# A change to a kernel

A Trainium2 kernel in raw Bass. Each change is traced through the code before it is run; then its result is given, and at the end why.

## The inputs

From the reference program:

~~~python
D_MODEL = 1024
BATCH = 1
SEQ = 1024
DEPTH = 2
GRID_W = 64
CTX_LEN = 256
HEAD_DIM = 64
ROPE_THETA = 10000.0
ROPE_PAIRS_PER_AXIS = HEAD_DIM // 4
QBLOCK = 128
WINDOW = 128
A_HEADS = 8
A_KV_HEADS = 2
B_HEADS = 4
B_V_DIM = 2 * HEAD_DIM
C_HEADS = 8
C_KV_HEADS = 2
N_BRANCHES = 3
A_WIDTH = A_HEADS * HEAD_DIM
B_WIDTH = B_HEADS * B_V_DIM
C_WIDTH = C_HEADS * HEAD_DIM
Q_SIZES = (A_HEADS * HEAD_DIM, B_HEADS * 2 * HEAD_DIM, C_HEADS * HEAD_DIM, N_BRANCHES * D_MODEL)
KV_SIZES = (A_KV_HEADS * HEAD_DIM, A_KV_HEADS * HEAD_DIM, B_HEADS * 2 * HEAD_DIM, B_HEADS * B_V_DIM,
            C_KV_HEADS * HEAD_DIM, C_KV_HEADS * HEAD_DIM)
Q_COLS = sum(Q_SIZES)
IN_COLS = Q_COLS + sum(KV_SIZES)
N_GROUPS = 4
EXPERTS_PER_GROUP = 8
N_EXPERTS = N_GROUPS * EXPERTS_PER_GROUP
TOP_K = 2
EXPERT_HIDDEN = D_MODEL // 2
N_MOD = 6
EPS = 1e-6
NEG_INF = -1e30
kernel_name = "hybrid_diffusion_backbone_ctx_prefix"
~~~

The reference program's inputs, by name, type and shape:

~~~text
x: float32 [1, 1024, 1024]
c: float32 [1, 1024]
ctx: float32 [1, 256, 1024]
c_ctx: float32 [1024]
w_ada: float32 [2, 1024, 6144]
b_ada: float32 [2, 6144]
w_in: float32 [2, 1024, 6144]
a_qnorm: float32 [2, 64]
a_knorm: float32 [2, 64]
b_qnorm: float32 [2, 64]
b_knorm: float32 [2, 64]
c_qnorm: float32 [2, 64]
c_knorm: float32 [2, 64]
lambda_q1: float32 [2, 64]
lambda_k1: float32 [2, 64]
lambda_q2: float32 [2, 64]
lambda_k2: float32 [2, 64]
b_subln: float32 [2, 128]
c_sink: float32 [2, 8]
w_branch_a: float32 [2, 512, 1024]
w_branch_b: float32 [2, 512, 1024]
w_branch_c: float32 [2, 512, 1024]
w_out: float32 [2, 1024, 1024]
w_router_group: float32 [2, 1024, 4]
w_router_expert: float32 [2, 1024, 32]
w_exp_gate: float32 [2, 32, 1024, 512]
w_exp_up: float32 [2, 32, 1024, 512]
w_exp_down: float32 [2, 32, 512, 1024]
~~~

## The kernel

This version passes the check below. Parts that the changes do not touch are left out, as marked.

~~~python
from collections import namedtuple
from contextlib import ExitStack
import math
import numpy as np
import concourse.bass as bass
from concourse import mybir
P = 128
F32 = mybir.dt.float32
F32R = mybir.dt.float32r
BF16 = mybir.dt.bfloat16
I32 = mybir.dt.int32
U32 = mybir.dt.uint32
# ... lines 13 to 16 left out
DEPTH, D, SEQ, CTX = 2, 1024, 1024, 256
# ... lines 18 to 31 left out
NG, EG, NE, EH = 4, 8, 32, 512
# ... lines 33 to 35 left out
    def __init__(self, sem, slots=0, unit=1):
        self.sem, self.slots, self.unit = sem, slots, unit
    def done(self, g):
        return (g + (1 + self.slots)) * self.unit
# ... lines 40 to 43 left out
def later(g, lag):
    return not isinstance(g, int) or g >= lag
# ... lines 46 to 77 left out
def stage_modulation(nc, io, scr):
    GROUPS, STRIPS, RING = DEPTH * N_MOD * D // 2048, 4, 12
    with Stage(nc, "modulation") as st:
# ... lines 81 to 85 left out
        acc = [st.ps(f"mod_acc{b}", [P, 512]) for b in range(2)]
# ... lines 87 to 95 left out
        with nc.Block() as block:
# ... lines 97 to 124 left out
            def _(pe):
                pe.wait_ge(silu.sem, silu.done(0))
                for g in range(GROUPS):
                    if later(g, 2):
                        pe.wait_ge(add.sem, add.done((g - 2) * STRIPS + STRIPS - 1))
                    for k in range(KD):
                        i = g * KD + k
                        pe.wait_ge(w_in[i % RING].sem, w_in[i % RING].done(i // RING))
                        for j in range(STRIPS):
                            m = pe.matmul(acc[g % 2][32 * j:32 * j + 2, :], sT[:, k, :],
# ... lines 135 to 137 left out
            def _(dve):
                dve.wait_ge(b_in.sem, b_in.done(GROUPS * STRIPS - 1))
                for g in range(GROUPS):
# ... lines 141 to 143 left out
                    for j in range(STRIPS):
                        q = slice(32 * j, 32 * j + 2)
                        dve.tensor_tensor(row[g % 2][q, :], acc[g % 2][q, :], bias[q, g, :], ALU.add
# ... lines 147 to 161 left out
def project_heads(nc, io, scr, l, nq, st, inner, ident, hT):
# ... lines 163 to 189 left out
    acc = [st.ps(f"proj_acc{b}", [P, 512], inner) for b in range(4)]
# ... lines 191 to 223 left out
    def exists(p):
        return not isinstance(p, int) or 0 <= p <= 5
# ... lines 226 to 231 left out
    def table_of(kind, p, s, which, n):
        row = min(tile_of(p, s), NL)
        if isinstance(kind, int):
            tb = table[:, kind, row, which, :]
        else:
            tb = table[:, ds(kind, 1), row, which, :].rearrange("p o d -> p (o d)")
        return tb.unsqueeze(1).to_broadcast([P, n, HD])
    w_in = io["w_heads"][l].rearrange("(k p) n -> p k n", p=P)
    with nc.Block() as block:
        @block.sync
        def _(sp):
# ... lines 243 to 284 left out
            def body(p):
                for s in range(steps(p)):
# ... lines 287 to 297 left out
                    if s in (3, 6) and exists(p + 1):
                        load(p + 1, s // 6)
                    q, r = lagged(p, s - 3)
                    if exists(q):
# ... lines 302 to 310 left out
        def _(act):
            def split(p, hf):
# ... lines 313 to 315 left out
                act.copy(w_split[hf][:, 0, :, :], w_raw[hf][:, :, :]).then_inc(w_hi.sem, 1)
            def stage_heads(p, s):
# ... lines 318 to 321 left out
                act.copy(staged[b][:, :, :], turn[b][:, :].rearrange("p (h n) -> p h n", h=4)).then_inc(ev.sem, 1)
            def round_heads(p, s):
# ... lines 324 to 327 left out
                act.copy(halves[b][:, :, 0, :], turned[b][:, :].rearrange("p (h d) -> p h d", h=4)
# ... lines 329 to 336 left out
            def norm_hi(t):
                act.wait_ge(ntr.sem, ntr.done(t))
                act.copy(hT[:, 0, :, t * P:(t + 1) * P], acc_h[:, :].rearrange("p (k n) -> p k n", k=KD)
                         ).then_inc(nhi.sem, 1)
            def body(p):
                for s in range(steps(p)):
# ... lines 343 to 350 left out
                    if s == steps(p) // 2 + 2 and exists(p + 1):
                        split(p + 1, 0)
                    q, r = lagged(p, s - 2)
                    lag = exists(q) and not is_value(q, r)
                    if is_value(p, s):
# ... lines 356 to 363 left out
                        act.copy(v_staged[b][:, :], acc[s % 4][:, 0:HALF]).then_inc(v_ev.sem, 1)
# ... lines 365 to 368 left out
                    act.activation(square[b][:, :], acc[s % 4][:, 0:HALF], ACT.Square).then_inc(sq.sem, 1)
# ... lines 370 to 372 left out
                    if exists(q1):
# ... lines 374 to 382 left out
        def _(dve):
# ... lines 384 to 415 left out
            def body(p):
                for s in range(steps(p)):
# ... lines 418 to 425 left out
                    if s == steps(p) // 2 + 2 and exists(p + 1):
# ... lines 427 to 438 left out
                    if exists(q):
# ... lines 440 to 445 left out
                    dve.tensor_tensor(normed[b][:, :].rearrange("p (h d) -> p h d", h=4),
                                      acc[s % 4][:, 0:HALF].rearrange("p (h d) -> p h d", h=4),
# ... lines 448 to 464 left out
        def _(pool):
# ... lines 466 to 475 left out
            def body(p):
                for s in range(steps(p)):
# ... lines 478 to 494 left out
                    if exists(q):
# ... lines 496 to 507 left out
        def _(pe):
            def transposes(p, s):
                g, b = first(p) + s, s % 2
                pe.wait_ge(hl.sem, hl.done(g))
                pe.wait_ge(hh.sem, hh.done(g))
                if later(g, 2):
                    pe.wait_ge(ev.sem, ev.done(g - 2))
                for h in range(4):
                    m = pe.transpose(turn[b][:, h * P:(h + 1) * P],
                                     halves[b][:, h, :, :].rearrange("p c d -> p (c d)").bitcast(F32), ident[:, :])
                m.then_inc(tr.sem, 1)
# ... lines 519 to 525 left out
            def body(p):
                for s in range(steps(p)):
# ... lines 528 to 540 left out
                    for i, (a, c) in enumerate(((0, 0), (0, 1), (1, 0))):
                        for k in range(KD):
                            m = pe.matmul(acc[s % 4][:, 0:HALF], hT[:, a, k, t * P:(t + 1) * P],
# ... lines 544 to 547 left out
                    if exists(q) and not is_value(q, r):
# ... lines 549 to 570 left out
Attention = namedtuple("Attention", "sync_first sync sync_last tensor scalar vector gpsimd qk pv yd last y_out")
AttentionBuffers = namedtuple("AttentionBuffers", "const_in ident keys queries values probs probsT out stat scores acc "
                              "halves halves_out")
def attend_gqa(nc, io, scr, l, nq, st, shared, banded, first=None, before_it=None):
    q_slot, k_slot, v_col, y_col = (16, SLOT_CK, P, 2 * 512) if banded else (0, SLOT_AK, 0, 0)
    NS = 2 * nq
    tag = "c" if banded else "a"
    ident, keys, queries, values, probs, probsT, out, stat, scores, acc, halves, halves_out = (
        shared.ident, shared.keys, shared.queries, shared.values, shared.probs, shared.probsT, shared.out,
        shared.stat, shared.scores, shared.acc, shared.halves, shared.halves_out)
    k_in, q_in, v_in, y_out = ([st.dma(f"{tag}_{n}{b}") for b in range(2)] for n in (
        "keys_loaded", "queries_loaded", "values_loaded", "out_stored"))
    qk, mx, nb, ex, tr, ca, cv, pv, hc, tb, sm, rc, yd = (st.event(f"{tag}_{n}") for n in (
# ... lines 584 to 594 left out
    steps = [Step(s % nq, banded) for s in range(NS)]
# ... lines 596 to 599 left out
    def wait_copied(eng, i, s):
        if exists(i):
            eng.wait_ge(ca.sem, ca.done(i * NS + s))
            if by_dve(i, s) is not None:
                eng.wait_ge(cv.sem, cv.done(by_dve(i, s)))
    def before(i, s):
        return (i, s) if s >= 0 else (i - 1, s + NS)
    def exists(i):
        return not isinstance(i, int) or i >= 0
# ... lines 609 to 623 left out
    def loads(sp):
        def load(i, b):
            if isinstance(i, int) and i == 0 and first:
                sp.wait_ge(first.qk.sem, first.qk.done(4 * NS - 1))
                sp.wait_ge(first.pv.sem, first.pv.done(4 * NS - 1))
            if not isinstance(i, int) or i > 0:
                sp.wait_ge(qk.sem, qk.done((i - 1) * NS + (b + 1) * nq - 1))
            for half in range(2):
                for rep in range(2):
                    sp.dma_start(keys[b][rep * HD:(rep + 1) * HD, half, :].bitcast(F32),
                                 scr["qk"][ds(i // 2 + k_slot, 1), half * HD:(half + 1) * HD, :].rearrange(
                                     "o p n -> (o p) n")).then_inc(k_in[b].sem, 16)
            sp.dma_start(queries[b][:, :].bitcast(F32),
                         scr["qk"][ds(i * 2 + b + q_slot, 1), :, :].rearrange("o p n -> (o p) n")
                         ).then_inc(q_in[b].sem, 16)
            if not isinstance(i, int) or i > 0:
                sp.wait_ge(pv.sem, pv.done((i - 1) * NS + (b + 1) * nq - 1))
            sp.dma_start(values[b][:, :, :], scr["v"].rearrange("(t p) n -> p t n", p=P)[
                :, :, ds(v_col + (i // 2) * HD, HD)]).then_inc(v_in[b].sem, 16)
        def store(i, b):
            sp.wait_ge(yd.sem, yd.done(i * NS + (b + 1) * nq - 1))
            sp.dma_start(scr["y"][0:nq * P, :].rearrange("(t p) n -> p t n", p=P)[
                :, :, ds(y_col + (i * 2 + b) * HD, HD)], out[b][:, :, :]).then_inc(y_out[b].sem, 16)
        return load, store
    def sync_first(sp):
        load, _ = loads(sp)
        if banded:
            sp.dma_start(band[:, :, :], io["k_band"]).then_inc(band_in.sem, 16)
            sp.dma_start(sink[:, :], io["c_sink"][l].partition_broadcast(P)).then_inc(band_in.sem, 16)
        load(0, 0)
        load(0, 1)
    def sync(sp):
        load, store = loads(sp)
        def body(i):
            if exists(i - 1):
                store(i - 1, 1)
                load(i, 1)
            store(i, 0)
            if not isinstance(i, int) or i < 3:
                load(i + 1, 0)
        body(0)
        with sp.Fori(1, 3) as i:
            body(i)
        body(3)
        store(3, 1)
    def sync_last(sp):
        for b in range(2):
            sp.wait_ge(y_out[b].sem, y_out[b].done(3))
    def tensor(pe):
        def transposes(i, s):
            g, b, sx = i * NS + s, s % 2, steps[s]
            pe.wait_ge(ex.sem, ex.done(g))
            for j in range(sx.n):
                m = pe.transpose(scores[b][:, j * P:(j + 1) * P], probs[b][:, j * P:(j + 1) * P], ident[:, :])
            m.then_inc(tr.sem, 1)
        def sum_values(i, s):
            g, b, sx, hb = i * NS + s, s % 2, steps[s], s // nq
            wait_copied(pe, i, s)
            if later(g, 2):
                pe.wait_ge(yd.sem, yd.done(g - 2))
            if s % nq == 0:
                pe.wait_ge(v_in[hb].sem, v_in[hb].done(i))
            for j, kt in enumerate(sx.tiles):
                half = slice(j % 2 * HD, (j % 2 + 1) * HD)
                m = pe.matmul(acc[b][half, 0:P], values[hb][:, kt, :], probsT[b][:, j, :],
                              start=(j < 2), stop=(j >= sx.n - 2))
            m.then_inc(pv.sem, 1)
        def turn_back(i, s):
            g, b = i * NS + s, s % 2
            pe.wait_ge(hc.sem, hc.done(g))
            pe.matmul(acc[b][:, P:P + HD], halves_out[b][:, :], halves[:, :], start=True, stop=True
                      ).then_inc(tb.sem, 1)
        def body(i):
            for s in range(NS):
                g, b, hb, sx = i * NS + s, s % 2, s // nq, steps[s]
                if s % nq == 0:
                    pe.wait_ge(k_in[hb].sem, k_in[hb].done(i * 4 + 3))
                    pe.wait_ge(q_in[hb].sem, q_in[hb].done(i))
                wait_copied(pe, *before(i, s - 2))
                for col, a, n in sx.runs:
                    masked = sx.mask0 is not None and a < NL
                    for half in range(2):
                        m = pe.matmul(scores[b][:, col:col + n * P], queries[hb][:, sx.t * P:(sx.t + 1) * P],
                                      keys[hb][:, half, a * P:(a + n) * P], start=(half == 0),
                                      stop=(half == 1 and not masked))
                    if masked:
                        m = pe.matmul(scores[b][:, col:col + n * P], ident_r[:, :],
# ... lines 711 to 722 stand in the diff
        if banded:
            pe.wait_ge(const_split.sem, const_split.done(1))
            pe.wait_ge(before_it.yd.sem, before_it.yd.done(before_it.last))
        else:
            pe.wait_ge(const_in.sem, const_in.done(0))
            pe.wait_ge(halves_ready.sem, halves_ready.done(0))
        bodies(pe, body)
        turn_back(3, NS - 3)
        transposes(3, NS - 1)
        sum_values(3, NS - 2)
        sum_values(3, NS - 1)
        turn_back(3, NS - 2)
        turn_back(3, NS - 1)
    def scalar(act):
        def copy_out(i, s):
            g, b, n = i * NS + s, s % 2, steps[s].by_act
            act.wait_ge(tr.sem, tr.done(g))
            if later(g, 2):
# ... lines 741 to 752 stand in the diff
                act.activation(probs[b][:, 0:sx.n * P], scores[b][:, sx.cols], ACT.Exp, scale=SCORE_SCALE,
                               bias=stat[:, s % 4, 1:2], accum_out=stat[:, s % 4, 2:3]).then_inc(ex.sem, 1)
                if banded:
                    act.activation(stat[:, s % 4, 4:5], sink[:, ds(i * 2 + s // nq, 1)], ACT.Exp,
                                   bias=stat[:, s % 4, 1:2]).then_inc(es.sem, 1)
        if banded:
# ... lines 759 to 764 stand in the diff
            if n == n1:
                return
            dve.wait_ge(tr.sem, tr.done(g))
            if later(g, 2):
# ... lines 769 to 780 stand in the diff
                dve.wait_ge(es.sem, es.done(g))
                dve.tensor_tensor(stat[:, k, 5:6], stat[:, k, 2:3], stat[:, k, 4:5], ALU.add
                                  ).then_inc(sm.sem, 1)
                dve.wait_ge(sm.sem, sm.done(g))
            total = 5 if banded else 2
            dve.reciprocal(stat[:, k, 3:4], stat[:, k, total:total + 1]).then_inc(rc.sem, 1)
            dve.wait_ge(rc.sem, rc.done(g))
            dve.wait_ge(tb.sem, tb.done(g))
            if s % nq == 0 and exists(i - 1):
                dve.wait_ge(y_out[hb].sem, y_out[hb].done(i - 1))
            elif s % nq == 0 and first:
                dve.wait_ge(first.y_out[hb].sem, first.y_out[hb].done(3))
            dve.tensor_scalar(out[hb][:, s % nq, :], acc[b][:, P:P + HD], stat[:, k, 3:4], None, ALU.mult
                              ).then_inc(yd.sem, 1)
        def body(i):
            for s in range(NS):
                g, b, k, sx = i * NS + s, s % 2, s % 4, steps[s]
                dve.wait_ge(qk.sem, qk.done(g))
                dve.tensor_reduce(stat[:, k, 0:1], scores[b][:, sx.cols], AX.X, ALU.max).then_inc(mx.sem, 1)
                dve.wait_ge(mx.sem, mx.done(g))
                if banded:
                    dve.tensor_scalar(stat[:, k, 1:2], stat[:, k, 0:1], -SCORE_SCALE,
                                      neg_sink[:, ds(i * 2 + s // nq, 1)], ALU.mult, ALU.min
                                      ).then_inc(nb.sem, 1)
                else:
                    dve.tensor_scalar(stat[:, k, 1:2], stat[:, k, 0:1], -SCORE_SCALE, None, ALU.mult
                                      ).then_inc(nb.sem, 1)
                q, r = before(i, s - 1)
                if exists(q):
                    copy_out(q, r)
# ... lines 811 to 819 stand in the diff
            dve.tensor_copy(band_r[:, :, :], band[:, :, :]).then_inc(const_split.sem, 1)
            dve.tensor_scalar(neg_sink[:, :], sink[:, :], -1.0, None, ALU.mult).then_inc(const_split.sem, 1)
            dve.wait_ge(const_split.sem, const_split.done(2))
        else:
            dve.wait_ge(const_in.sem, const_in.done(0))
            dve.tensor_tensor(halves[:, :], ident[:, 0:HD], ident[:, HD:P], ALU.add).then_inc(halves_ready.sem, 1)
# ... lines 826 to 833 stand in the diff
def lambda_init(l):
    return 0.8 - 0.6 * math.exp(-0.3 * l)
def attend_b(nc, io, scr, l, nq, st, shared, before_it):
    NH, VD = 4, 2 * HD
    ident = shared.ident
    keys = st.sb("b_keys", [P, 2, 2, 2, T], F32R)
    values = st.sb("b_values", [P, 2, NT, VD])
    out = st.sb("b_out", [P, 2, nq, VD])
    queries = st.sb("b_queries", [P, 2, T], F32R)
    p0 = [st.sb(f"p0_{b}", [P, T]) for b in range(2)]
    p1 = [st.sb(f"p1_{b}", [P, T]) for b in range(2)]
    probsT = [st.sb(f"b_probsT{b}", [P, NT, P]) for b in range(2)]
    lam_in = st.sb("lambda_vectors", [P, 4, HD])
    lam_mul = st.sb("lambda_products", [P, 2, HD])
    lam = st.sb("lambda", [P, 8])
    stat = st.sb("b_stat", [P, 2, 12])
    scores, acc = shared.scores, shared.acc
    lam_ld = st.dma("lambdas_loaded")
    k_in, v_in, y_out = st.dma("b_keys_loaded"), st.dma("b_values_loaded"), st.dma("b_out_stored", 2)
    q_in = [st.dma(f"b_queries_loaded{b}") for b in range(2)]
    qk = [st.event(f"b_scores_done{c}") for c in range(2)]
    mx = [st.event(f"b_row_max{c}") for c in range(2)]
    nb = [st.event(f"b_bias_ready{c}") for c in range(2)]
    ex = [st.event(f"b_exp_done{c}") for c in range(2)]
    lm, cf, df, tr, ca, pv, rc, yd = (
        st.event("lambda_step"), st.event("coefficient_step"), st.event("b_difference"),
        st.event("b_probs_transposed"), st.event("b_copied_out"), st.event("b_values_summed"),
        st.event("b_reciprocal"), st.event("b_out_ready"))
    dd, p1_scaled = st.event("difference_by_dve"), st.event("p1_scaled")
    taken = st.event("pool_waits_taken")
    steps = [Step(t, False) for t in range(nq)]
    def before(n, s):
        return (n, s) if s >= 0 else (n - 1, s + nq)
    def exists(n):
        return not isinstance(n, int) or n >= 0
    def heads(eng, body):
        body(0)
        with eng.Fori(1, NH) as n:
            body(n)
    def loads(sp):
        def load_kv(n, par, prev):
            if prev is not None:
                sp.wait_ge(qk[1].sem, qk[1].done(prev * nq + nq - 1))
            for half in range(2):
                for rep in range(2):
                    for c in range(2):
                        sp.dma_start(keys[rep * HD:(rep + 1) * HD, ds(par, 1), c, half, :].rearrange(
                                         "p o n -> p (o n)").bitcast(F32),
                                     scr["qk"][ds(n * 2 + (SLOT_BK + c), 1), half * HD:(half + 1) * HD, :
                                               ].rearrange("o p n -> (o p) n")).then_inc(k_in.sem, 16)
            if prev is not None:
                sp.wait_ge(pv.sem, pv.done(prev * nq + nq - 1))
            sp.dma_start(values[:, ds(par, 1), :, :].rearrange("p o t n -> p (o t) n"),
                         scr["v"].rearrange("(t p) n -> p t n", p=P)[:, :, ds(n * VD + 2 * P, VD)]
                         ).then_inc(v_in.sem, 16)
        def load_q(n, half):
            a, b = (0, nq // 2 * P) if half == 0 else (nq // 2 * P, nq * P)
            if not isinstance(n, int) or n > 0:
                sp.wait_ge(qk[1].sem, qk[1].done((n - 1) * nq + b // P - 1))
            sp.dma_start(queries[:, :, a:b].bitcast(F32), scr["qk"][ds(n * 2 + 8, 2), :, a:b].rearrange(
                "c p n -> p c n")).then_inc(q_in[half].sem, 16)
        def store(n):
            sp.wait_ge(yd.sem, yd.done(n * nq + nq - 1))
            sp.dma_start(scr["y"][0:nq * P, :].rearrange("(t p) n -> p t n", p=P)[
                :, :, ds(512 + n * VD, VD)],
                out[:, ds(n % 2, 1), :, :].rearrange("p o t n -> p (o t) n")).then_inc(y_out.sem, 16)
        return load_kv, load_q, store
    def sync_first(sp):
        load_kv, load_q, _ = loads(sp)
        y_out.credit(sp)
        for j, name in enumerate(("lambda_q1", "lambda_q2", "lambda_k1", "lambda_k2")):
            sp.dma_start(lam_in[:, j, :], io[name][l].partition_broadcast(P)).then_inc(lam_ld.sem, 16)
        load_kv(0, 0, None)
        load_q(0, 0)
        load_q(0, 1)
        load_kv(1, 1, None)
    def sync(sp):
        load_kv, load_q, store = loads(sp)
        load_q(1, 0)
        load_q(1, 1)
# ... lines 914 to 922 left out
    def tensor(pe):
        def transposes(n, s):
            g, b, sx = n * nq + s, s % 2, steps[s]
            pe.wait_ge(df.sem, df.done(g))
            pe.wait_ge(dd.sem, dd.done(g))
            if not isinstance(g, int) or g < NH * nq - 1:
                pe.wait_ge(ex[0].sem, ex[0].done(g + 1))
            else:
                pe.wait_ge(ex[1].sem, ex[1].done(g - 1))
            for j in range(sx.n):
                m = pe.transpose(scores[1 - b][:, j * P:(j + 1) * P], p0[b][:, j * P:(j + 1) * P], ident[:, :])
            m.then_inc(tr.sem, 1)
        def sum_values(n, s):
# ... lines 936 to 941 left out
            for j, kt in enumerate(sx.tiles):
                v = values[:, ds(n % 2, 1), kt, :].rearrange("p o n -> p (o n)")
                m = pe.matmul(acc[b][:, 0:VD], probsT[b][:, j, :], v, start=(j == 0), stop=(j == sx.n - 1))
            m.then_inc(pv.sem, 1)
# ... lines 946 to 953 left out
        def body(n):
            for s in range(nq):
# ... lines 956 to 966 left out
                q, r = before(n, s - 2)
                if exists(q):
                    sum_values(q, r)
                q, r = before(n, s - 1)
                if exists(q):
# ... lines 972 to 977 left out
    def scalar(act):
        def copy_out(n, s):
            g, b, w = n * nq + s, s % 2, steps[s].n
            act.wait_ge(tr.sem, tr.done(g))
            if later(g, 2):
                act.wait_ge(pv.sem, pv.done(g - 2))
            act.copy(probsT[b][:, 0:w, :], scores[1 - b][:, 0:w * P].rearrange("p (j n) -> p j n", n=P)
# ... lines 985 to 991 left out
        def body(n):
            for s in range(nq):
# ... lines 994 to 1001 left out
                q, r = before(n, s - 1)
                if exists(q):
# ... lines 1004 to 1008 left out
    def vector(dve):
# ... lines 1010 to 1031 left out
        def finish(n, s):
            g, b = n * nq + s, s % 2
            dve.wait_ge(pv.sem, pv.done(g))
            if s == 0:
                dve.wait_ge(y_out.sem, y_out.free(n))
            dve.tensor_scalar(out[:, ds(n % 2, 1), s, :].rearrange("p o n -> p (o n)"), acc[b][:, 0:VD],
                              stat[:, b, 8:9], None, ALU.mult).then_inc(yd.sem, 1)
        def body(n):
            for s in range(nq):
                q, r = before(n, s - 1)
                if exists(q):
# ... lines 1043 to 1045 left out
                q, r = before(n, s - 2)
                if exists(q):
# ... lines 1048 to 1073 left out
    return Attention(sync_first, sync, sync_last, tensor, scalar, vector, gpsimd, qk, pv, yd, NH * nq - 1, y_out)
def stage_attend(nc, io, scr, l, nq):
    with Stage(nc, f"attend{l}") as st:
        shared = AttentionBuffers(
# ... lines 1078 to 1082 left out
            st.sb("two_identities", [P, HD]), [st.sb(f"halves_out{b}", [P, P]) for b in range(2)])
# ... lines 1084 to 1114 left out
def stage_merge(nc, io, scr, l, nq):
# ... lines 1116 to 1120 left out
    with Stage(nc, f"merge{l}") as st:
# ... lines 1122 to 1134 left out
        acc = st.ps("acc", [P, 6, 512])
# ... lines 1136 to 1168 left out
        with nc.Block() as block:
# ... lines 1170 to 1216 left out
            def _(act):
                def split(c, f, b):
                    if c < len(chunks):
# ... lines 1220 to 1222 left out
                        act.copy(w_split[b][:, 0, :, :], w_raw[b][:, :, :]).then_inc(wh.sem, 1)
# ... lines 1224 to 1231 left out
                def round_y(c, number, i, j):
# ... lines 1233 to 1235 left out
                    act.copy(yT[:, 0, j * KB:(j + 1) * KB, i * P:(i + 1) * P],
                             turn[number % 2][:, :].rearrange("p (j n) -> p j n", n=P)).then_inc(yh.sem, 1)
                def body(c, f):
                    w = chunks[c][1] * P
                    for b in range(3):
# ... lines 1241 to 1248 left out
                        act.activation(gate[b][:, 0:w], acc[:, b, 0:w], ACT.Sigmoid).then_inc(sg.sem, 1)
# ... lines 1250 to 1255 left out
                    act.copy(m_split[:, 0, 0:w], m_sum[:, 0:w]).then_inc(mh.sem, 1)
# ... lines 1257 to 1265 left out
            def _(dve):
# ... lines 1267 to 1293 left out
                def body(c, f):
                    w = chunks[c][1] * P
                    for b in range(3):
# ... lines 1297 to 1309 left out
                        if b == 0:
                            if not isinstance(f, int) or f + c * KD > 0:
                                dve.wait_ge(ml.sem, ml.done(f + c * KD - 1))
                            dve.tensor_tensor(m_sum[:, 0:w], gate[b][:, 0:w], acc[:, 3 + b, 0:w], ALU.mult
                                              ).then_inc(pt.sem, 1)
                            continue
                        dve.tensor_tensor(part[:, 0:w], gate[b][:, 0:w], acc[:, 3 + b, 0:w], ALU.mult
# ... lines 1317 to 1335 left out
            def _(pe):
                PASSES = ((0, 0), (1, 0), (0, 1))
                def gate_pass(c, f, b, i):
                    w, (a, x) = chunks[c][1] * P, PASSES[i]
                    for k in range(KD):
                        m = pe.matmul(acc[:, b, 0:w], w_split[b][:, a, k, :], hT[:, x, k, 0:w],
# ... lines 1342 to 1344 left out
                def branch(c, f, b):
                    w = chunks[c][1] * P
                    for i, (a, x) in enumerate(PASSES):
                        for k in range(KB):
                            m = pe.matmul(acc[:, 3 + b, 0:w], w_split[b][:, a, KD + k, :], yT[:, x, b * KB + k, 0:w],
# ... lines 1350 to 1416 left out
def output_and_route(nc, io, scr, l, nq, st, inner, ident, logits):
# ... lines 1418 to 1431 left out
    acc = [st.ps(f"out_acc{b}", [P, D], inner) for b in range(2)]
# ... lines 1433 to 1449 left out
    with nc.Block() as block:
# ... lines 1451 to 1491 left out
        def _(act):
            def copy(t, b):
                act.wait_ge(tr.sem, tr.done(t))
                if later(t, 2):
                    act.wait_ge(lm.sem, lm.done(t - 2))
                act.copy(hT[b][:, :, :], acc_t[:, :].rearrange("p (k n) -> p k n", k=KD)).then_inc(cp.sem, 1)
            def body(p, who):
                for b in range(2):
                    t = p * 2 + b
                    if not isinstance(t, int) or t > 0:
                        copy(t - 1, 1 - b)
# ... lines 1503 to 1508 left out
            for k in range(KD):
                act.wait_ge(w_in[k % RAW].sem, w_in[k % RAW].done(k // RAW))
                act.copy(w[:, 0, k, :], w_raw[k % RAW][:, :]).then_inc(wh.sem, 1)
            pairs(act, body)
            copy(nq - 1, 1)
# ... lines 1514 to 1516 left out
        def _(dve):
# ... lines 1518 to 1521 left out
            def body(p, who):
                for b in range(2):
# ... lines 1524 to 1527 left out
                    dve.tensor_tensor(o[b][:, :], acc[b][:, :], gate[:, who, :], ALU.mult).then_inc(gd.sem, 1)
# ... lines 1529 to 1558 left out
        def _(pe):
            PASSES = ((0, 0), (0, 1), (1, 0))
            def first_output():
                pe.wait_ge(m_in[0].sem, m_in[0].done(1))
                for k in range(KD):
                    pe.wait_ge(wl.sem, wl.done(k))
                    for hf in range(D // 512):
                        for i, (a, c) in enumerate(PASSES):
                            m = pe.matmul(acc[0][:, hf * 512:(hf + 1) * 512], mT[0][:, a, k, :],
# ... lines 1568 to 1570 left out
            def output(p, b):
# ... lines 1572 to 1575 left out
                for hf in range(D // 512):
                    for i, (a, c) in enumerate(PASSES):
                        for k in range(KD):
                            m = pe.matmul(acc[b][:, hf * 512:(hf + 1) * 512], mT[b][:, a, k, :],
# ... lines 1580 to 1582 left out
            def transposes(t, b):
                pe.wait_ge(hd.sem, hd.done(t))
                if later(t, 1):
                    pe.wait_ge(cp.sem, cp.done(t - 1))
                for k in range(KD):
                    m = pe.transpose(acc_t[:, k * P:(k + 1) * P], h[b][:, k * P:(k + 1) * P], ident[:, :])
                m.then_inc(tr.sem, 1)
# ... lines 1590 to 1618 left out
def deal_rows(nc, io, scr, l, nq, st, inner, logits, row_of, weight, jobs, more_pairs, raw, raw_in):
# ... lines 1620 to 1640 left out
    acc = st.ps("rank_acc", [P, nq + 1, NE], inner)
# ... lines 1642 to 1645 left out
    with nc.Block() as block:
# ... lines 1647 to 1657 left out
        def _(dve):
# ... lines 1659 to 1701 left out
            step(dve.tensor_copy(base[:, :], acc[:, nq, :]))
# ... lines 1703 to 1710 left out
            step(dve.tensor_scalar(place[:, :, :], acc[:, 0:nq, :], float(P), None, ALU.is_ge))
            step(dve.tensor_tensor(place[:, :, :], place[:, :, :],
                                   base[:, :].unsqueeze(1).to_broadcast([P, nq, NE]), ALU.mult))
            step(dve.tensor_tensor(place[:, :, :], acc[:, 0:nq, :], place[:, :, :], ALU.add))
# ... lines 1715 to 1738 left out
        def _(pe):
            pe.wait_ge(dv.sem, dv.done(marks["both"] - 1))
            for t in range(nq + 1):
                for u in range(min(t, nq - 1) + 1):
                    m = pe.matmul(acc[:, t, :], (earlier_b if u == t else ones_b)[:, :], both_b[:, u, :],
# ... lines 1744 to 1764 left out
def run_experts(nc, io, scr, l, nq, st, inner, ident, jobs, more_pairs, raw, raw_in):
# ... lines 1766 to 1806 left out
    with nc.Block() as block:
# ... lines 1808 to 1853 left out
        def _(act):
            n_pairs = load_count(act)
            def split(n, g):
                if later(g, 1):
                    act.wait_ge(products[n].sem, products[n].done(g - 1))
                for half in range(2):
                    act.wait_ge(raw_in[n][half].sem, raw_in[n][half].done(g))
                    act.copy(w[n][:, 0, half, :], raw[n][:, half, :]).then_inc(w_hi[n].sem, 1)
            def rows_hi(g):
# ... lines 1863 to 1865 left out
                act.copy(xT[:, 0, :, :], acc_x[:, :].rearrange("p (k n) -> p k n", n=P)).then_inc(xh.sem, 1)
            def result(g, b, i):
# ... lines 1868 to 1870 left out
                act.copy(y[b][:, :], acc_y[:, :]).then_inc(yd.sem, 1)
                act.wait_ge(yd.sem, yd.done(g))
                act.dma_start(scr["ye"][ds(g * P, P), :], y[b][:, :]).then_inc(y_out[b].sem, 16)
            def body(i, last):
                for b in range(2):
# ... lines 1876 to 1887 left out
                    act.copy(hT[:, 0, :, :], acc_h[:, :].rearrange("p (k n) -> p k n", n=P)).then_inc(hh.sem, 1)
# ... lines 1889 to 1931 left out
        def _(pe):
# ... lines 1933 to 1940 left out
            def into_hidden(n, acc, g):
                for half in range(2):
                    wait_split(pe, n, half, g)
                    for i, (a, c) in enumerate(PASSES):
                        for k in range(KD // 2):
                            m = pe.matmul(acc[:, :], xT[:, a, half * (KD // 2) + k, :],
# ... lines 1947 to 2121 left out
~~~

## The check

Each version is built for the chip and then run in the instruction-level simulator with its race detector on. The run must end, and the outputs must be finite and agree with the reference within bounds. A version can fail by a data race, a semaphore race, a deadlock, NaN or inf, wrong values, a read of memory that it has not written, or a refusal by the build. The simulator fills memory that was never written with NaN and refuses most reads of bytes that still belong to an earlier tile. The race detector takes semaphore waits and drains, with what follows from them, as order. Queue order serves between TensorE's matmuls and transposes, except in the row-tile case below; on another engine it does not order a compute instruction's write after an earlier compute instruction's read, whatever the distance. It also counts as data races, when nothing orders them, two engines on one PSUM bank and 32-partition quadrant, reads included; two matmuls from different row tiles of one tiling mode into one bank and quadrant; and two Pool instructions in which different Q7 cores both read or both write the same 16 partitions, the cores being counted from each operand's start partition. A wait on an engine's compute instruction covers its earlier compute instructions. Most reads of SBUF or PSUM bytes last written under another tensor's name are refused, padding included.

## Change 1, to the kernel above

~~~diff
--- before.py
+++ after.py
@@ -711,12 +711,12 @@
                                       band_r[:, sx.mask0:sx.mask0 + n, :].rearrange("p t n -> p (t n)"),
                                       start=False, stop=True)
                 m.then_inc(qk.sem, 1)
+                q, r = before(i, s - 1)
+                if exists(q):
+                    transposes(q, r)
                 q, r = before(i, s - 3)
                 if exists(q):
                     turn_back(q, r)
-                q, r = before(i, s - 1)
-                if exists(q):
-                    transposes(q, r)
                 q, r = before(i, s - 2)
                 if exists(q):
                     sum_values(q, r)
@@ -741,12 +741,21 @@
                 act.wait_ge(pv.sem, pv.done(g - 2))
             act.copy(probsT[b][:, 0:n, :], scores[b][:, 0:n * P].rearrange("p (j n) -> p j n", n=P)
                      ).then_inc(ca.sem, 1)
+        def copy_halves(i, s):
+            g, b = i * NS + s, s % 2
+            act.wait_ge(pv.sem, pv.done(g))
+            if later(g, 2):
+                act.wait_ge(tb.sem, tb.done(g - 2))
+            act.copy(halves_out[b][:, :], acc[b][:, 0:P]).then_inc(hc.sem, 1)
         def body(i):
             for s in range(NS):
                 g, b, sx = i * NS + s, s % 2, steps[s]
                 q, r = before(i, s - 1)
                 if exists(q):
                     copy_out(q, r)
+                q, r = before(i, s - 3)
+                if exists(q):
+                    copy_halves(q, r)
                 act.wait_ge(nb.sem, nb.done(g))
                 if later(g, 2):
                     act.wait_ge(tr.sem, tr.done(g - 2))
@@ -759,6 +768,8 @@
             act.wait_ge(band_in.sem, band_in.done(1))
         bodies(act, body)
         copy_out(3, NS - 1)
+        for s in range(NS - 3, NS):
+            copy_halves(3, s)
     def vector(dve):
         def copy_out(i, s):
             g, b, n, n1 = i * NS + s, s % 2, steps[s].by_act, steps[s].n
@@ -769,12 +780,6 @@
                 dve.wait_ge(pv.sem, pv.done(g - 2))
             dve.tensor_copy(probsT[b][:, n:n1, :], scores[b][:, n * P:n1 * P].rearrange(
                 "p (j n) -> p j n", n=P)).then_inc(cv.sem, 1)
-        def copy_halves(i, s):
-            g, b = i * NS + s, s % 2
-            dve.wait_ge(pv.sem, pv.done(g))
-            if later(g, 2):
-                dve.wait_ge(tb.sem, tb.done(g - 2))
-            dve.tensor_copy(halves_out[b][:, :], acc[b][:, 0:P]).then_inc(hc.sem, 1)
         def finish(i, s):
             g, b, hb, k = i * NS + s, s % 2, s // nq, s % 4
             if banded:
@@ -811,9 +816,6 @@
                 q, r = before(i, s - 3)
                 if exists(q):
                     finish(q, r)
-                q, r = before(i, s - 2)
-                if exists(q):
-                    copy_halves(q, r)
         if banded:
             dve.wait_ge(band_in.sem, band_in.done(1))
             dve.tensor_copy(ident_r[:, :], ident[:, :]).then_inc(const_split.sem, 1)
@@ -826,8 +828,6 @@
         bodies(dve, body)
         copy_out(3, NS - 1)
         finish(3, NS - 3)
-        copy_halves(3, NS - 2)
-        copy_halves(3, NS - 1)
         finish(3, NS - 2)
         finish(3, NS - 1)
     return Attention(sync_first, sync, sync_last, tensor, scalar, vector, gpsimd, qk, pv, yd, 4 * NS - 1, y_out)
~~~

### Trace

1. Hunks in order.
 - PE `body`: `transposes(s-1)` moves ahead of `turn_back(s-3)`. Touches `scores`, `acc`, `tr`, `tb`, and the waits on `ex` and `hc`.
 - ACT: gains `copy_halves`, reading `acc[b][:, 0:P]`, writing `halves_out[b]`, waiting on `pv` and `tb`, incrementing `hc`. It is called at lag 3, between `copy_out(s-1)` and the wait on `nb`.
 - ACT tail: after `copy_out(3, NS - 1)`, `copy_halves` for NS-3, NS-2, NS-1.
 - DVE: the `copy_halves` definition goes.
 - DVE `body`: the lag-2 call goes.
 - DVE tail: its two calls go.
 The PE tail after `bodies(pe, body)` is in no hunk.

2. Is the new operand legal? `act.copy(halves_out[b][:, :], acc[b][:, 0:P])` reads PSUM and writes SBUF. The Trainium skill's PSUM page lets ScalarE read PSUM. The bytes of `acc[b][:, 0:P]` come from `sum_values` of the same g, ordered by `pv.done(g)`. Legal and written first.

3. Does the PSUM bank of `acc[b]` gain a conflict? For g=5, b=1: `sum_values(5)` waits `yd.done(3)`, so DVE's `finish(3)` read is over; ACT then waits `pv.done(5)`. `turn_back(5)` waits `hc.done(5)`, so PE writes columns P:P+HD only after the ACT read. `finish(5)` waits `tb.done(5)`. `sum_values(7)` waits `yd.done(5)`. The chain ACT, PE, DVE, PE is serial within the bank, so no conflict there.

4. Can `halves_out[b]` be overwritten while PE reads it? ACT at g waits `tb.done(g - 2)`, and `turn_back(g-2)` is the last reader of that buffer. For g=0 and 1 no `tb` wait is made, but `pv.done(g)` is waited, and a wait on PE's instruction covers its earlier ones, an earlier pass's `turn_back` among them. `hc` now has one incrementing engine, ACT, in g order. Closed.

5. First trips in the body (i=0). At s=0 to 2 there is no lag-3 work. At s=3, PE issues scores 3, then `transposes(2)`, which needs ex 3 from ACT's step 2, then `turn_back(0)`, which needs hc 1. ACT at s=3 does `copy_out(2)`, needing tr 3, which PE has already issued; then `copy_halves(0)`, needing pv 1, from PE's step 2. The new PE order lets this proceed. `sum_values(1)` follows.

6. Middle trip, s=8. PE: `transposes(7)`, then `turn_back(5)`, then `sum_values(6)`. ACT: `copy_out(7)` after tr 8, then `copy_halves(5)` after pv 6 (PE step 7) and tb 4 (PE step 6). DVE: `copy_out(7)` where it has a share, then `finish(5)` after tb 6. PE's `sum_values(6)` needs yd of 4, from DVE's step 7. No cycle. Across outer trips, `before` maps s=0, lag 3 to (i-1, NS-3), which preserves the same relation.

7. Last body trip, i=3, s=NS-1. PE ends with `transposes(NS-2)`, `turn_back(NS-4)`, `sum_values(NS-3)`. ACT ends with `copy_out(NS-2)`, `copy_halves(NS-4)`, then the exponential of NS-1. With nq=8 as an example, NS=16, the final g is 63, and the tail owes `hc` for g=61, 62, 63.

8. Does the PE tail agree with the ACT tail? PE runs `turn_back(3, NS - 3)` first and `transposes(3, NS - 1)` second. `turn_back` begins with `pe.wait_ge(hc.sem, hc.done(g))`: g=61 needs hc 62, and the body has raised it to 61. ACT first runs `copy_out(3, NS - 1)`, which begins with `act.wait_ge(tr.sem, tr.done(g))`: g=63 needs tr 64, and PE has raised it to 63. The 62nd `hc` increment is in `copy_halves(3, NS-3)`, behind that wait on ACT's queue. The 64th `tr` increment is in `transposes(3, NS - 1)`, behind PE's wait.

9. Could anything else supply either count? DVE no longer increments `hc`; only `transposes` increments `tr`. The body reordering of step 5 removed exactly this cycle inside the loop, while the printed PE tail keeps the old order. DVE's tail `copy_out(3, NS - 1)` also waits on `tr` where it has a share, and then it stalls too.

10. Forecast: both waits are fixed in queue order, so the stall is certain on every schedule, at the end of the first attention pass that uses this function. No race or illegal operand was found ahead of it. PE waits for `hc` and ACT for `tr` for ever: a deadlock.

Verdict before the run: it deadlocks (chance of passing: 3 in 100).

### Result

The version deadlocked.

~~~text
DeadlockException: Deadlock detected!
simulate(): machine quiescent with 15 timeline(s) still parked — deadlock:
  Core 0: PE waits for ACT, ACT waits for PE.
  The program has branches, so an instruction said to be still to come may never run.
  Core 0: PE is stuck at I-8976 (Matmult, kernel.py:694): attend0_a_halves_copied (Sem179) is 77 and must be >= 78. ACT I-11206 (TensorCopy, kernel.py:749) would add 1, but comes 3 instructions after I-11202, where ACT is stuck; 2 more instructions would add to it.
  Core 0: ACT is stuck at I-11202 (EventSemaphore, just before kernel.py:742): attend0_a_probs_transposed (Sem175) is 79 and must be >= 80. PE I-8979 (Matmult, kernel.py:677) would add 1, but comes 2 instructions after I-8976, where PE is stuck.
  Core 0: PL is stuck at I-13574 (EventSemaphore, just before kernel.py:1068): attend0_coefficient_step (Sem202) is 0 and must be >= 3. DVE I-12420 (Reciprocal, kernel.py:1021) would add 1, but comes 17 instructions after 
~~~

## Trying a fix

Step 8 found it. With NS=20, `attend0_a_halves_copied` at 77, needing 78, is `turn_back(3, NS - 3)` for g=77; `attend0_a_probs_transposed` at 79, needing 80, is `copy_out(3, NS - 1)` for g=79. The PE tail has to take the body's new order.

~~~diff
--- before.py
+++ after.py
@@ -728,6 +728,6 @@
             pe.wait_ge(halves_ready.sem, halves_ready.done(0))
         bodies(pe, body)
+        transposes(3, NS - 1)
         turn_back(3, NS - 3)
-        transposes(3, NS - 1)
         sum_values(3, NS - 2)
         sum_values(3, NS - 1)
~~~

`transposes(3, NS - 1)` needs only the last exponential, which ACT issues inside its body, so tr reaches 80, `copy_out` passes and `copy_halves` raises hc to 78. The later tail waits then resolve in order, and the counts stay the same. The banded pass shares this code. The remaining risk is a fault hidden in the later attention passes, where the shared `acc` and `halves_out` appear ordered through pv, hc, tb and yd. Chance of passing: 93 in 100.

The patched version passed the check.

The run confirms the pairing of the two tails and shows no second fault in any of the attention passes; the patched version was not run on a chip. The patch cures the fault, keeps the whole change, and adds no wait. "The PE tail has to take the body's new order" is too strong: ACT's tail could instead call `copy_halves(3, NS - 3)` before `copy_out(3, NS - 1)`, since PE's body supplies the `pv` and `tb` counts it needs.

## Why change 1 failed

The rule is in the code: each queue serves its waits in fixed order, so an increment behind an unserved wait cannot release the queue that this wait depends on. The Trainium skill's page on debugging hangs names unsatisfiable semaphore waits as a cause of hangs, so a chip would hang too (not run).

The passing kernel had the same PE tail, but DVE called `copy_halves` at lag 2, so the copy for NS - 3 was made inside the body.

The trace in hindsight. Step 8 decided it, with step 9 excluding another supplier. Steps 7 and 8 used a stated example, "nq=8", so "g=61 needs hc 62, and the body has raised it to 61" does not give the run's numbers: there the last g is 79, not 63. The relation is unchanged.

In step 9, "DVE's tail `copy_out(3, NS - 1)` also waits on `tr`" rests on left-out lines: it returns early `if n == n1`, and the definition of `by_act` is not printed. Step 3 likewise rests on the unprinted bank layout of `acc`.

The failing run settles that the body ran through in the first pass, as steps 5 and 6 traced.

To carry over. When a pipelined helper moves to another engine or to another lag, pair the tails after the loop wait by wait, as well as the bodies: for each wait on one queue, check that its increment does not stand behind a wait on another queue that can be served only after the first wait has passed.
